# A change to a kernel

A Trainium2 kernel in Tile. Each change is traced through the code before it is run; then its result is given, and at the end why.

## The inputs

From the reference program:

~~~python
D_MODEL = 2048
BATCH = 1
SEQ = 256
DEPTH = 2
N_HEADS = 32
N_KV_GROUPS = 4
HEADS_PER_GROUP = N_HEADS // N_KV_GROUPS
D_K = 96
D_V = 64
CMP_BLOCK = 32
CMP_STRIDE = 16
CMP_HIDDEN = 256
SLC_BLOCK = 64
N_SLC = 16
WINDOW = 512
Q_BLOCK = 128
N_BUCKETS = 32
MAX_DISTANCE = 128
POOL_WINDOWS = (2, 4, 8, 16)
N_POOL_GROUPS = len(POOL_WINDOWS)
POOL_GROUP = D_MODEL // N_POOL_GROUPS
D_FF = -(-8 * D_MODEL // (3 * 256)) * 256
EPS = 1e-6
NEG_INF = -1e30
FORCE_SCORE = 1e9
N_NSA_LAYERS = (DEPTH + 1) // 2
N_POOL_LAYERS = DEPTH // 2
Q_WIDTH = N_HEADS * D_K
K_WIDTH = N_KV_GROUPS * D_K
V_WIDTH = N_KV_GROUPS * D_V
GATE_WIDTH = 3 * N_HEADS
NSA_SPLITS = (Q_WIDTH, K_WIDTH, V_WIDTH, K_WIDTH, V_WIDTH, K_WIDTH, V_WIDTH, GATE_WIDTH)
NSA_PROJ = sum(NSA_SPLITS)
kernel_name = 'nsa_pool_interleaved_hybrid'
_drawn_inputs = setup_inputs
def setup_inputs(seed: int = 0) -> dict:
    key = jax.random.key(seed)
    ks = jax.random.split(key, 24)
    A, P = N_NSA_LAYERS, N_POOL_LAYERS
    return {
        'x': _normal(ks[0], (BATCH, SEQ, D_MODEL), 1.0),
        'norm_mix': 1.0 + _normal(ks[1], (DEPTH, D_MODEL), 0.02),
        'norm_ffn': 1.0 + _normal(ks[2], (DEPTH, D_MODEL), 0.02),
        'norm_final': 1.0 + _normal(ks[3], (D_MODEL,), 0.02),
        'rel_bias': _normal(ks[4], (N_BUCKETS, N_HEADS), 0.2),
        'nsa_w_in': _normal(ks[5], (A, D_MODEL, NSA_PROJ), D_MODEL ** -0.5),
        'nsa_pos_k': _normal(ks[6], (A, CMP_BLOCK, D_K), 0.1),
        'nsa_pos_v': _normal(ks[7], (A, CMP_BLOCK, D_V), 0.1),
        'nsa_ck_w1': _normal(ks[8], (A, CMP_BLOCK * D_K, CMP_HIDDEN), (CMP_BLOCK * D_K) ** -0.5),
        'nsa_ck_b1': _normal(ks[9], (A, CMP_HIDDEN), 0.01),
        'nsa_ck_w2': _normal(ks[10], (A, CMP_HIDDEN, D_K), CMP_HIDDEN ** -0.5),
        'nsa_cv_w1': _normal(ks[11], (A, CMP_BLOCK * D_V, CMP_HIDDEN), (CMP_BLOCK * D_V) ** -0.5),
        'nsa_cv_b1': _normal(ks[12], (A, CMP_HIDDEN), 0.01),
        'nsa_cv_w2': _normal(ks[13], (A, CMP_HIDDEN, D_V), CMP_HIDDEN ** -0.5),
        'nsa_w_out': _normal(ks[14], (A, N_HEADS * D_V, D_MODEL), (N_HEADS * D_V) ** -0.5),
        'pool_w_in': _normal(ks[15], (P, D_MODEL, D_MODEL), D_MODEL ** -0.5),
        'pool_w_grp': _normal(ks[16], (P, N_POOL_GROUPS, POOL_GROUP, POOL_GROUP), POOL_GROUP ** -0.5),
        'pool_scale': 1.0 + _normal(ks[17], (P, D_MODEL), 0.1),
        'pool_w_out': _normal(ks[18], (P, D_MODEL, D_MODEL), D_MODEL ** -0.5),
        'ffn_w_gu': _normal(ks[19], (DEPTH, D_MODEL, 2 * D_FF), D_MODEL ** -0.5),
        'ffn_w_down': _normal(ks[20], (DEPTH, D_FF, D_MODEL), D_FF ** -0.5),
    }
def setup_inputs(seed=0):
    import zlib
    import numpy as np
    out = dict(_drawn_inputs(seed))
    spreads = {}
    factors = {'norm_mix': 3.778,
     'norm_ffn': 2.997,
     'norm_final': 8.66,
     'nsa_pos_k': 8.0,
     'nsa_ck_b1': 25.108,
     'nsa_cv_b1': 32.206,
     'nsa_pos_v': 3.08}
    for name, (base, spread) in spreads.items():
        noise = np.random.default_rng([zlib.crc32(name.encode()), seed]).standard_normal(out[name].shape)
        drawn = base * np.exp(spread * noise) if base else spread * noise
        out[name] = __import__('jax').numpy.asarray(drawn.astype(out[name].dtype))
    for name, factor in factors.items():
        out[name] = (out[name] * factor).astype(out[name].dtype)
    return out
~~~

## The kernel

This version passes the check below.

~~~python
import math
from contextlib import ExitStack, nullcontext
from itertools import chain
import numpy as np
import concourse.bass as bass
import concourse.tile as tile
from concourse import mybir
from concourse.masks import make_identity
F32 = mybir.dt.float32
F32R = mybir.dt.float32r
AF = mybir.ActivationFunctionType
OP = mybir.AluOpType
AX = mybir.AxisListType
P = 128
D = 2048
S = 256
KC = D // P
NH = 32
G = 4
HG = NH // G
DK = 96
DV = 64
CB = 32
CS = 16
CH = 256
NC = S // CS - 1
DFF = 5632
FT = DFF // P
EPS = 1e-6
NEG = -1e30
WINDOWS = (2, 4, 8, 16)
GROUPS = (3, 2, 1, 0)
BEHIND = 2
LATE = 6
BLK = 1024
VG = 304
QT = NH // 4 * 3
KQ = CS // 4
N5 = 512
NJ = D // N5
FJ = DFF // N5
F1 = 3 * P
XW = S + F1
GC = G * CS
_c = 0
COLS = {}
for _n, _w in (
    ("g_mix1", KC), ("g_ffn0", KC), ("g_ffn1", KC), ("scale", KC), ("b1k", 2),
    ("b1v", 2), ("posk", 6 * KQ), ("posv", CS), ("w2k", 2 * DK), ("w2v", 2 * DV),
    ("valid", 2 * CS), ("tbl", NH), ("onehot", S),
):
    COLS[_n] = (_c, _c + _w)
    _c += _w
NSMALL = _c
def nsa_pool_trunk(ctx, tc, first, xn, small, band, gfin, w_qk, w_vg, w1k, w1v, w_o,
                   p_in, p_grp, p_out, gu, down, out):
    nc = tc.nc
    ctx.enter_context(nc.allow_non_contiguous_dma(reason="overlapping rows of the bias"))
    cst = ctx.enter_context(tc.tile_pool(name="cst", bufs=1))
    wp = ctx.enter_context(tc.tile_pool(name="wp", bufs=3))
    xgp = ctx.enter_context(tc.tile_pool(name="xgp", bufs=1))
    tmp = ctx.enter_context(tc.tile_pool(name="tmp", bufs=2))
    mm = ctx.enter_context(tc.tile_pool(name="mm", bufs=2, space=bass.MemoryType.PSUM))
    RAW, SPL = 5, 3
    OFF = 24
    stream = []
    def blocks(w, width, sizes, off=0):
        k0 = 0
        for n in sizes:
            stream.append((w[:, k0 * width:(k0 + n) * width], n * width, off))
            k0 += n
    def tiles(w, n, sizes):
        for j in range(n):
            blocks(w[j], P, sizes, OFF)
    tiles(w_qk, 8, (8, 8))
    VB = (3, 3, 3, 3, 2, 2)
    blocks(w_vg[0], VG, VB)
    blocks(w_vg[1], VG, VB)
    large = stream[:]
    del stream[:]
    blocks(w1k, CH, (4,) * 6)
    blocks(w1v, CH, (4,) * 4)
    small_blocks = stream[:]
    del stream[:]
    for i, b in enumerate(large):
        stream.append(b)
        if 8 <= i < 14 or 16 <= i < 20:
            stream.append(small_blocks.pop(0))
    tiles(w_qk[8:], QT, (8, 8))
    def wide(w, n, kc):
        for j in range(n):
            blocks(w[j], N5, (2,) * (kc // 2))
    wide(w_o, NJ, KC)
    wide(gu[0], 2 * FJ, KC)
    wide(down[0], NJ, FT)
    for i, g in enumerate(GROUPS):
        wide(p_in[g:g + 1], 1, KC)
        if i:
            blocks(p_grp[GROUPS[i - 1]], BLK, (1, 1), OFF)
    mark = len(stream)
    wide(p_out, NJ, KC)
    late = stream[:]
    del stream[mark + LATE:], late[:mark + LATE]
    blocks(p_grp[GROUPS[-1]], BLK, (1, 1), OFF)
    stream += late
    wide(gu[1], 2 * FJ, KC)
    wide(down[1], NJ, FT)
    PARK = KC // 4
    parked = {}
    tail = stream[-PARK:]
    del stream[-PARK:]
    last = len(stream) - (NJ * FT // 2 - PARK)
    for i, b in enumerate(tail):
        parked[last + 8 + 9 * i] = i
        stream.insert(last + 8 + 9 * i, b)
    raws, parts = {}, {}
    state = {"dma": 0, "split": 0, "used": 0, "acc": 0, "more": None, "turn": 4}
    def emit_dma(b):
        src, n, _ = stream[b]
        t = wp.tile([P, BLK], F32, name="wraw", bufs=RAW)
        raws[b] = t
        return nc.sync.dma_start(t[:, :n], src)
    def split_tiles(off):
        return [wp.tile([P, BLK + 64], F32R, name=n, bufs=SPL)[:, off:off + BLK]
                for n in ("whi", "wlo")]
    def emit_split(b):
        _, n, off = stream[b]
        t = raws.pop(b)
        if b in parked:
            for c in range(2):
                hi, lo = xg[4 * parked[b] + 2 * c:4 * parked[b] + 2 * c + 2]
                w = t[:, c * N5:(c + 1) * N5]
                nc.scalar.activation(hi, w, AF.Copy)
                nc.vector.tensor_tensor(lo, w, hi.bitcast(F32), op=OP.subtract)
            return
        hi, lo = split_tiles(off)
        nc.scalar.activation(hi[:, :n], t[:, :n], AF.Copy)
        state["lo"] = nc.vector.tensor_tensor(lo[:, :n], t[:, :n], hi[:, :n].bitcast(F32),
                                              op=OP.subtract).ins
        parts[b] = (hi, lo)
    def ahead(b):
        while state["split"] < min(len(stream), b + SPL):
            while state["dma"] <= state["split"]:
                emit_dma(state["dma"])
                state["dma"] += 1
            emit_split(state["split"])
            state["split"] += 1
        while state["dma"] < min(len(stream), b + RAW):
            emit_dma(state["dma"])
            state["dma"] += 1
    later = []
    def some(n=None):
        with tc.issue_after(state["lo"]):
            for f in later[:n]:
                f()
        del later[:n]
    def next_block(beside=0):
        while True:
            b = state["used"]
            ahead(b)
            state["used"] += 1
            if b not in parked:
                some(beside)
                return parts.pop(b)
    def bank(own=False):
        i = state["acc"]
        state["acc"] += 1
        if state["more"] is None or own or i % state["turn"] == 0:
            return mm.tile([P, 512], F32, name="acc")
        return state["more"].tile([P, 512], F32, name="acc")
    def product(ps, hi, lo, x, first, last):
        nc.tensor.matmul(ps, hi, x[:, :S], start=first, stop=False)
        nc.tensor.matmul(ps, hi, x[:, S:], start=False, stop=False)
        nc.tensor.matmul(ps, lo, x[:, :S], start=False, stop=last)
    def gemm(rhs, sizes=(8, 8), others=None):
        ps = bank()[:, :S]
        k, n = 0, sum(sizes)
        for s in sizes:
            hi, lo = next_block()
            for i in range(s):
                product(ps, hi[:, i * P:(i + 1) * P], lo[:, i * P:(i + 1) * P], rhs[k],
                        k == 0, k == n - 1)
                k += 1
            if others is not None:
                next(others)
        return ps
    def wide_steps(rhs, own=False, apart=0, beside=0, between=None):
        ps = [bank(own) for _ in range(2)]
        n = len(rhs)
        def step(k, hi, lo, t, a=0, b=N5, o=None, first=0):
            xa, xb = (rhs[k][:, i * S + t * P:i * S + (t + 1) * P] for i in range(2))
            o = ps[t][:, a:b] if o is None else o
            nc.tensor.matmul(o, xa, hi[:, a:b], start=k == first, stop=False)
            nc.tensor.matmul(o, xa, lo[:, a:b], start=False, stop=False)
            state["mm"] = nc.tensor.matmul(o, xb, hi[:, a:b], start=False, stop=k == n - 1).ins
        for k in range(n - apart):
            if between is not None and k == 2 * LATE:
                some()
                between()
            yield
            if k % 2 == 0:
                w = next_block(beside)
            for t in range(2):
                step(k, *(a[:, k % 2 * N5:(k % 2 + 1) * N5] for a in w), t)
        some()
        half = N5 // 2
        if apart:
            ps.append(bank()[:, :half])
        for t, a, b in ((0, 0, N5), (1, 0, half), (1, half, N5)):
            own = {"o": ps[-1], "first": n - apart} if a else {}
            if apart:
                with tc.issue_after(state["mm"]):
                    for i in range(apart):
                        step(n - apart + i, *xg[2 * i:2 * i + 2], t, a, b, **own)
        return ps
    def rest_of(steps):
        while True:
            try:
                next(steps)
            except StopIteration as e:
                return e.value
    def wide_gemm(*args, **kw):
        return rest_of(wide_steps(*args, **kw))
    sm = cst.tile([P, NSMALL], F32, name="sm")
    eps = cst.tile([P, 1], F32, name="eps")
    def col(name, i=None, p=P):
        a, b = COLS[name]
        return sm[:p, a:b] if i is None else sm[:p, a + i:a + i + 1]
    ident = cst.tile([P, P], F32, name="ident")
    make_identity(nc, ident)
    ones = cst.tile([P, P + P // 4], F32, name="ones")[:, :P]
    nc.vector.memset(ones, 1.0)
    nc.scalar.activation(eps, ones[:, 0:1], AF.Copy, scale=EPS)
    xg = [xgp.tile([P, 2 * S], F32R, name=f"xg{c}") for c in range(KC)]
    rst = xgp.tile([P, S], F32, name="rst")
    rcol = xgp.tile([P, 2], F32, name="rcol")
    def spread(c, x, gain):
        f = col(gain, c) if isinstance(gain, str) else gain
        nc.scalar.activation(xg[c][:, :S], x, AF.Copy, scale=f)
        nc.vector.scalar_tensor_tensor(xg[c][:, S:], x, f, xg[c][:, :S].bitcast(F32),
                                       op0=OP.mult, op1=OP.subtract)
    def row_scale(sums):
        tot = tmp.tile([P, 2], F32, name="tot")
        a = tmp.tile([P, 2], F32, name="na")
        t = tmp.tile([P, 2], F32, name="nt")
        nc.vector.tensor_reduce(tot, sums, axis=AX.X, op=OP.add)
        nc.scalar.activation(t, tot, AF.Sqrt, scale=1.0 / D, bias=eps)
        nc.vector.tensor_scalar(a, tot, 1.0 / D, EPS, op0=OP.mult, op1=OP.add)
        nc.vector.reciprocal(rcol, t)
        nc.vector.scalar_tensor_tensor(t, rcol, -0.5, rcol, op0=OP.mult, op1=OP.mult)
        nc.vector.tensor_tensor(t, t, a, op=OP.mult)
        nc.vector.scalar_tensor_tensor(rcol, t, 1.5, rcol, op0=OP.add, op1=OP.mult)
    at = ctx.enter_context(ExitStack())
    ap = at.enter_context(tc.tile_pool(name="ap", bufs=1, reuse_waits="tile"))
    kt = {a: ap.tile([DK, G, 528], F32R, name=f"kt{a}") for a in "hl"}
    vt = [ap.tile([P, 2, G, 2, DV], F32R, name=f"v{t}") for t in range(2)]
    vc = ap.tile([6 * CS, G, 2, P], F32R, name="vc")
    gall = ap.tile([P, 6 * NH], F32, name="gall")
    gates = gall[:, :4 * NH].rearrange("p (h k) -> p h k", k=4)
    gatec = gall[:, 4 * NH:].rearrange("p (t h) -> p t h", t=2)
    rq = ap.tile([P, 2], F32, name="rq")
    skew = tc.dram_tile([NH, 528], F32, name="skew")
    with tc.tile_pool(name="first", bufs=1, reuse_waits="tile") as fp, \
            tc.tile_pool(name="psF", bufs=6, space=bass.MemoryType.PSUM) as psF:
        state["more"] = psF
        warm = fp.tile([P, S], F32R, name="warm")
        nc.vector.memset(warm.bitcast(F32), 0.0)
        ps = psF.tile([P, 512], F32, name="acc")
        for _ in range(14):
            nc.tensor.matmul(ps[:, :S], warm[:, :P], warm, start=True, stop=True)
        wx = [fp.tile([P, KC + XW], F32, name="wx0")]
        gain0 = wx[0][:, :KC]
        xr = fp.tile([P, 2, D], F32, name="xr")
        ssq0 = fp.tile([P, 2, 2], F32, name="ssq0")
        quarters = [(t, i) for t in range(2) for i in range(2)]
        half = [slice(i * (D // 2), (i + 1) * (D // 2)) for i in range(2)]
        def load_rows(t, i):
            with tc.issue_after(state["wx"].ins):
                state["wx"] = nc.sync.dma_start(xr[:, t, half[i]], xn[t * P:(t + 1) * P, half[i]])
        def load_weights():
            with tc.issue_after(state["wx"].ins):
                state["wx"] = emit_dma(state["dma"])
                state["dma"] += 1
        w1 = []
        for k in range(KC):
            if k:
                wx.append(fp.tile([P, XW], F32, name="wx", bufs=12))
            n = wx[k].shape[1]
            o = KC + k * XW if k else 0
            cuts = (0, n) if k else (0, KC + S + P, n)
            for i, (a, b) in enumerate(zip(cuts, cuts[1:])):
                with tc.issue_after(state["wx"].ins) if k else nullcontext():
                    load = (nc.scalar if i else nc.sync).dma_start(wx[k][:, a:b],
                                                                   first[:, o + a:o + b])
                if k or i == 0:
                    state["wx"] = load
            spread(k, wx[k][:, n - XW:n - F1], gain0[:, k:k + 1])
            hi, lo = split_tiles(OFF)
            for a, b in ((0, P), (P, F1)) if k == 0 else ((0, F1),):
                t = wx[k][:, n - F1 + a:n - F1 + b]
                state["hi"] = nc.scalar.activation(hi[:, a:b], t, AF.Copy).ins
                nc.vector.tensor_tensor(lo[:, a:b], t, hi[:, a:b].bitcast(F32), op=OP.subtract)
            w1.append((hi, lo))
        load_weights()
        load_weights()
        for q in quarters:
            load_rows(*q)
        load_weights()
        load_weights()
        nc.sync.dma_start(sm, small)
        def heads(ps, j, dst):
            nc.vector.tensor_tensor(dst[:, j, :], ps[:DK], rst[:DK], op=OP.mult)
            nc.vector.tensor_tensor(dst[32 * j:32 * j + 32, 3, :], ps[DK:], rst[DK:], op=OP.mult)
        ps1 = [bank()[:, :S] for _ in range(3)]
        for k in range(KC):
            for j in range(3):
                hi, lo = (t[:, j * P:(j + 1) * P] for t in w1[k])
                product(ps1[j], hi, lo, xg[k], k == 0, k == KC - 1)
        ahead_of = gemm(xg)
        for t, i in quarters:
            sq = fp.tile([P, D // 2], F32, name="sq")
            with tc.issue_after(state["hi"]):
                nc.scalar.activation(sq, xr[:, t, half[i]], AF.Square,
                                     accum_out=ssq0[:, t, i:i + 1])
        row_scale(ssq0)
        ps = bank()[:, :S]
        for t in range(2):
            nc.tensor.transpose(ps[:, t * P:(t + 1) * P], rcol[:, t:t + 1].to_broadcast([P, P]),
                                ident)
        nc.scalar.activation(rst, ps, AF.Copy)
        nc.vector.tensor_scalar(rq, rcol, DK ** -0.5, None, op0=OP.mult)
        nc.gpsimd.memset(vc.bitcast(F32), 0.0)
        for a in "hl":
            nc.gpsimd.memset(kt[a][:, :, NC:CS].bitcast(F32), 0.0)
        rrow = fp.tile([NH, 528], F32, name="rrow")
        nc.gpsimd.memset(rrow, NEG)
        pr = bank()[:NH, :S]
        nc.tensor.matmul(pr, col("tbl", p=NH), col("onehot", p=NH), start=True, stop=True)
        nc.vector.tensor_copy(rrow[:, 271:271 + S], pr)
        nc.scalar.dma_start(skew, rrow)
        kab = fp.tile([P, 3 * KQ, GC + 2], F32, name="kab")
        vab = fp.tile([P, CS // 2, GC + 2], F32, name="vab")
        kv = kab.rearrange("p (m j) n -> p n m j", j=3)
        def block_rows(j):
            f = rst.rearrange("p (c m j) -> p c m j", m=KQ, j=4)
            ps = ps1[j].rearrange("p (c m j) -> p c m j", m=KQ, j=4)
            own, last = slice(j * CS, (j + 1) * CS), slice(3 * CS, 4 * CS)
            r = slice(32 * j, 32 * j + 32)
            nc.vector.tensor_tensor(kv[:DK, own], ps[:DK, :, :, :3], f[:DK, :, :, :3], op=OP.mult)
            nc.vector.tensor_tensor(kv[r, last], ps[DK:, :, :, :3], f[DK:, :, :, :3], op=OP.mult)
            for i in range(3):
                a = slice(32 * i, 32 * i + 32)
                nc.vector.tensor_tensor(kv[DK:, own, :, i], ps[a, :, :, 3], f[a, :, :, 3],
                                        op=OP.mult)
            nc.vector.tensor_tensor(kv[DK:, last, :, j], ps[DK:, :, :, 3], f[DK:, :, :, 3],
                                    op=OP.mult)
        def block_pairs(j, ps):
            f = rst.rearrange("p (c i k) -> p i c k", i=CS // 2, k=2)
            ps = ps.rearrange("p (c i k) -> p i c k", i=CS // 2, k=2)
            for g in range(2):
                a = slice(g * DV, (g + 1) * DV)
                o = (2 * j + g) * CS
                for k in range(2):
                    nc.vector.tensor_tensor(vab[k * DV:(k + 1) * DV, :, o:o + CS], ps[a, :, :, k],
                                            f[a, :, :, k], op=OP.mult)
        for t, name in ((kab, "posk"), (vab, "posv")):
            nc.gpsimd.tensor_copy(t[:, :, GC:], col(name).rearrange("p (i u) -> p i u", u=2))
        def sides(src, tag):
            n, w = src.shape[1:]
            t = fp.tile([P, n, 2, 2, GC], F32R, name="s" + tag)
            for o, m, to in ((0, GC - 1, 0), (GC, 1, GC - 1)):
                x = bass.AP(tensor=src.tensor, offset=src.offset + o,
                            ap=[list(src.ap[0]), [w, n], [1, 2], [1, m]])
                hi, lo = (t[:, :, :, a, to:to + m] for a in range(2))
                nc.scalar.activation(hi, x, AF.Copy)
                nc.vector.tensor_tensor(lo, x, hi.bitcast(F32), op=OP.subtract)
            return t
        fold = fp.tile([P, GC], F32, name="fold")
        nc.gpsimd.tensor_tensor(fold, ident[:, :GC], ident[:, GC:], op=OP.add)
        def hidden(ab, bias, tag):
            n = ab.shape[1]
            ps = bank()[:, :CH]
            for j in range(2 * n):
                if j % 4 == 0:
                    w = next_block()
                u, i = divmod(j, n)
                o = (j % 4) * CH
                hi, lo = (a[:, o:o + CH] for a in w)
                both = (ps, ab[:, i, u].rearrange("p a m -> p (a m)"), hi)
                one = (ps[:GC], ab[:, i, u, 0], lo)
                for a, b in enumerate((one, both) if j == 2 * n - 1 else (both, one)):
                    nc.tensor.matmul(*b, start=j == 0 and a == 0, stop=j == 2 * n - 1 and a == 1)
                if j % 4 == 3 and j < 2 * n - 1:
                    yield
            pre = fp.tile([P, CH], F32, name="pre" + tag)
            nc.scalar.activation(pre, ps, AF.Copy)
            yield
            turn = bank()
            hid = fp.tile([P, 2, GC], F32, name="hid" + tag)
            b = fp.tile([P, 2], F32, name="b" + tag)
            t2 = [turn[:, h * S:h * S + GC] for h in range(2)]
            for h, t in enumerate(t2):
                nc.tensor.matmul(t, pre[:, h * P:(h + 1) * P], fold, start=True, stop=True)
            for h, t in enumerate(t2):
                nc.vector.tensor_tensor(b[:, h:h + 1], t[:, GC - 1:], col(bias, h), op=OP.add)
                nc.scalar.activation(hid[:, h], t, AF.Gelu_apprx_tanh, bias=b[:, h:h + 1])
            return hid
        def block_keys():
            hk = yield from hidden(kab, "b1k", "k")
            pk = bank()[:DK, :GC]
            w2 = col("w2k").rearrange("p (h d) -> p h d", h=2)
            for h in range(2):
                nc.tensor.matmul(pk, w2[:, h], hk[:, h], start=h == 0, stop=h == 1)
            src = pk.rearrange("d (g n) -> d g n", g=G)[:, :, :NC]
            nc.scalar.activation(kt["h"][:, :, :NC], src, AF.Copy)
            nc.vector.tensor_tensor(kt["l"][:, :, :NC], src, kt["h"][:, :, :NC].bitcast(F32),
                                    op=OP.subtract)
        def block_values():
            hv = yield from hidden(vab, "b1v", "v")
            pv = bank()[:NC, :G * DV]
            w2 = col("w2v").rearrange("p (h d) -> p h d", h=2)
            for g in range(G):
                for h in range(2):
                    nc.tensor.matmul(pv[:, g * DV:(g + 1) * DV], hv[:, h, g * CS:g * CS + NC],
                                     w2[:, h], start=h == 0, stop=h == 1)
            src = pv.rearrange("n (g d) -> n g d", g=G)
            part = [fp.tile([NC, G, DV], F32R, name=f"vp{i}") for i in range(2)]
            nc.scalar.activation(part[0], src, AF.Copy)
            nc.vector.tensor_tensor(part[1], src, part[0].bitcast(F32), op=OP.subtract)
            for i, x in enumerate((0, 1, 0)):
                for e in range(2):
                    o = (2 * i + e) * CS
                    nc.sync.dma_start(vc[o:o + NC, :, e, :DV].bitcast(F32),
                                      part[x].bitcast(F32))
        small_ones = chain(block_keys(), block_values())
        kfs = []
        for br in range(2):
            kf = fp.tile([DK, G, S], F32, name="kf", bufs=2)
            for j in range(3):
                others = small_ones if br and j else None
                heads(gemm(xg, others=others) if br or j else ahead_of, j, kf)
                if br == 0:
                    with tc.issue_after(state["lo"]):
                        block_rows(j)
                elif j == 0:
                    kab = sides(kab, "kab")
                    nc.scalar.activation(fp.tile([P, 1], F32, name="early"), kab[:, 0, 0, 0, 0:1],
                                         AF.Gelu_apprx_tanh)
            kfs.append(kf)
        def key_parts(br):
            src = kfs[br].rearrange("d g (u s) -> d g u s", u=2)
            for u in range(2):
                o = CS + u * S + br * P
                dst = {a: kt[a][:, :, o:o + P] for a in "hl"}
                nc.scalar.activation(dst["h"], src[:, :, u], AF.Copy)
                nc.vector.tensor_tensor(dst["l"], src[:, :, u], dst["h"].bitcast(F32), op=OP.subtract)
        for j in range(2):
            block_pairs(j, gemm(xg, others=None if j else small_ones))
        vab = sides(vab, "vab")
        def row_values(br):
            ps = [bank()[:, :VG] for _ in range(2)]
            k = 0
            for n in VB:
                hi, lo = next_block()
                for i in range(n):
                    w = [a[:, i * VG:(i + 1) * VG] for a in (hi, lo)]
                    for t in range(2):
                        x = [xg[k][:, a * S + t * P:a * S + t * P + P] for a in range(2)]
                        nc.tensor.matmul(ps[t], x[0], w[0], start=k == 0, stop=False)
                        nc.tensor.matmul(ps[t], x[0], w[1], start=False, stop=False)
                        nc.tensor.matmul(ps[t], x[1], w[0], start=False, stop=k == KC - 1)
                    k += 1
                if k < KC:
                    yield
            src = [p[:, :G * DV].rearrange("s (g d) -> s g d", g=G) for p in ps]
            for t in range(2):
                hi, lo = (vt[t][:, br, :, a] for a in range(2))
                nc.scalar.activation(hi, src[t], AF.Copy, scale=rcol[:, t:t + 1])
                nc.vector.scalar_tensor_tensor(lo, src[t], rcol[:, t:t + 1], hi.bitcast(F32),
                                               op0=OP.mult, op1=OP.subtract)
            for t in range(2):
                sel, win = (gates[:, :, k - 2 * t] for k in (2, 3))
                places = ((0, 32, gatec[:, t, :]), (32, 48, sel[:, :16])) if br == 0 else (
                    (0, 16, sel[:, 16:]), (16, 48, win))
                for a, b, dst in places:
                    nc.scalar.activation(dst, ps[t][:, G * DV + a:G * DV + b], AF.Copy,
                                         scale=rcol[:, t:t + 1])
            yield
        for i, _ in enumerate(chain(row_values(0), row_values(1))):
            next(small_ones, None)
            if i in (2, 4):
                with tc.issue_after(state["lo"]):
                    key_parts(i // 2 - 1)
        for _ in small_ones:
            pass
        nc.scalar.activation(gall, gall, AF.Exp, scale=-1.0)
        nc.vector.tensor_scalar(gall, gall, 1.0, None, op0=OP.add)
        nc.vector.reciprocal(gall, gall)
    state["more"] = None
    op = ctx.enter_context(ExitStack())
    o_pool = op.enter_context(tc.tile_pool(name="o_pool", bufs=1, side="right", reuse_waits="tile"))
    oT = [o_pool.tile([P, 2 * S], F32R, name=f"oT{c}") for c in range(KC)]
    hp = at.enter_context(tc.tile_pool(name="hp", bufs=2, reuse_waits="tile"))
    psA = at.enter_context(tc.tile_pool(name="psA", bufs=1, space=bass.MemoryType.PSUM))
    bias = {}
    def load_bias(h):
        bias[h] = hp.tile([P, 400], F32, name="bias", bufs=3)
        nc.sync.dma_start(bias[h], bass.AP(tensor=skew.tensor, offset=skew.offset + h * 528,
                                           ap=[[1, P], [1, 400]]))
    def view(t, off, dims):
        return bass.AP(tensor=t.tensor, offset=t.offset + off, ap=[list(t.ap[0])] + dims)
    def scores(h, qs, pc):
        g, e = h // HG, h % 2
        ps = []
        for tok, c0, n in ((P, 0, 272), (P, 272, S), (0, 0, 272)):
            q = [qs[:, i, tok:tok + P] for i in range(2)]
            k = [kt[t][:, g, c0:c0 + n] for t in "hl"]
            o = psA.tile([P, 512], F32, name="ps_s", bufs=3)[:, :n]
            nc.tensor.matmul(o, q[0], k[0], start=True, stop=False)
            nc.tensor.matmul(o, q[0], k[1], start=False, stop=False)
            nc.tensor.matmul(o, q[1], k[0], start=False, stop=True)
            ps.append(o)
        b = bias.pop(h)
        if h + 3 < NH:
            load_bias(h + 3)
        p = hp.tile([P, 768], F32, name="prob", bufs=4)
        def logits(dst, src, t, c, dims):
            nc.vector.scalar_tensor_tensor(dst, src, rq[:, t:t + 1], view(b, 399 - c, dims),
                                           op0=OP.mult, op1=OP.add)
        two = [[0, 2], [-1, P]]
        logits(view(p, 0, [[S, 2], [1, P]]), ps[0][:, CS:], 1, 0, two)
        logits(pc[:, 1, e], ps[0][:, :CS], 1, CB - 1, [[-CS, CS]])
        logits(view(p, P, [[S, 2], [1, P]]), ps[1], 1, P, two)
        logits(p[:, 512:], ps[2][:, CS:], 0, P, two)
        logits(pc[:, 0, e], ps[2][:, :CS], 0, P + CB - 1, [[-CS, CS]])
        mx = hp.tile([P, 4], F32, name="mx")
        su = hp.tile([P, 4], F32, name="su")
        nc.vector.tensor_reduce(mx[:, 0:2], view(p, 0, [[S, 2], [1, S]]), axis=AX.X, op=OP.max,
                                negate=True)
        nc.vector.tensor_reduce(mx[:, 2:4], view(p, 512, [[P, 2], [1, P]]), axis=AX.X, op=OP.max,
                                negate=True)
        pieces = ((0, S), (S, S), (512, P), (640, P))
        for i, (o, n) in enumerate(pieces):
            nc.scalar.activation(p[:, o:o + n], p[:, o:o + n], AF.Exp, bias=mx[:, i:i + 1],
                                 accum_out=su[:, i:i + 1])
        nc.vector.reciprocal(su, su)
        nc.vector.tensor_tensor(su, su, gates[:, h, :], op=OP.mult)
        for i, (o, n) in enumerate(pieces[:2]):
            nc.scalar.activation(p[:, o:o + n], p[:, o:o + n], AF.Copy, scale=su[:, i:i + 1])
        low = view(p, 512, [[P, 2], [1, P]])
        nc.gpsimd.tensor_tensor(low, low, su[:, 2:, None].to_broadcast([P, 2, P]), op=OP.mult)
        return p
    def block_scores(h, pc):
        mx = hp.tile([P, 2, 2], F32, name="mxc")
        su = hp.tile([P, 2, 2], F32, name="suc")
        parts = hp.tile([P, 2, 3, 2, CS], F32R, name="pcp")
        def spread4(t):
            return t[:, :, :, None].to_broadcast([P, 2, 2, CS])
        nc.vector.tensor_reduce(mx, pc, axis=AX.X, op=OP.max, negate=True)
        nc.gpsimd.tensor_tensor(pc, pc, spread4(mx), op=OP.add)
        nc.scalar.activation(pc, pc, AF.Exp)
        nc.vector.tensor_reduce(su, pc, axis=AX.X, op=OP.add)
        nc.vector.reciprocal(su, su)
        nc.gpsimd.tensor_tensor(su, su, gatec[:, :, h:h + 2], op=OP.mult)
        nc.gpsimd.tensor_tensor(pc, pc, spread4(su), op=OP.mult)
        m = col("valid").rearrange("p (t n) -> p t n", t=2)
        nc.gpsimd.tensor_tensor(pc, pc, m[:, :, None, :].to_broadcast([P, 2, 2, CS]), op=OP.mult)
        x = pc.rearrange("p t e n -> p t (e n)")
        y = parts.rearrange("p t i e n -> p t i (e n)")
        nc.scalar.activation(y[:, :, :2], x[:, :, None, :].to_broadcast([P, 2, 2, 2 * CS]), AF.Copy)
        nc.gpsimd.tensor_tensor(y[:, :, 2], x, y[:, :, 0].bitcast(F32), op=OP.subtract)
        return parts
    def turned(p):
        ps = psA.tile([P, 512], F32, name="ps_t", bufs=2)
        for i, o in enumerate((512, 0, 640, S)):
            turn = nc.tensor.transpose(ps[:, i * P:(i + 1) * P], p[:, o:o + P], ident)
        state["turned"] = turn.ins
        th = hp.tile([P, 512], F32R, name="th", bufs=3)
        tl = hp.tile([P, 512], F32R, name="tl", bufs=3)
        nc.scalar.activation(th, ps, AF.Copy)
        nc.vector.tensor_tensor(tl, ps, th.bitcast(F32), op=OP.subtract)
        return th, tl
    def turned_rest(p2, pc):
        ps = psA.tile([P, 512], F32, name="ps_t", bufs=2)
        for i, (p, o) in enumerate(((p2[0], P), (p2[1], P), (p2[0], S + P), (p2[1], S + P))):
            nc.tensor.transpose(ps[:, i * P:(i + 1) * P], p[:, o:o + P], ident)
        th = hp.tile([P, 512], F32R, name="t1", bufs=2)
        tl = hp.tile([P, 512], F32R, name="t2", bufs=2)
        hi = nc.scalar.activation(th, ps, AF.Copy)
        lo = nc.vector.tensor_tensor(tl, ps, th.bitcast(F32), op=OP.subtract)
        state["rest"] = hi.ins, lo.ins
        ps = psA.tile([P, 512], F32, name="ps_t", bufs=2)
        for t in range(2):
            nc.tensor.transpose(ps[:6 * CS, t * P:(t + 1) * P],
                                pc[:, t].bitcast(F32).rearrange("p i e n -> p (i e n)"), ident)
        tcm = hp.tile([6 * CS, S], F32R, name="tcm", bufs=2)
        nc.scalar.activation(tcm, ps[:6 * CS, :S], AF.Copy)
        return th, tl, tcm
    def both_parts(br, g, t):
        return vt[t][:, br, g].rearrange("p a d -> p (a d)")
    def outputs(h, po, th, tl):
        g, e = h // HG, h % 2
        for br in range(2):
            for x in (th, tl):
                nc.tensor.matmul(po[:, e * S:(e + 1) * S], both_parts(br, g, 0),
                                 x[:, br * S:(br + 1) * S], start=not (e or br) and x is th,
                                 stop=False)
    def outputs_rest(h, po, th, tl, tcm):
        g = h // HG
        later_rows = po.rearrange("p (e t) -> p e t", e=2)[:, :, P:]
        for br in range(2):
            for x in (th, tl):
                nc.tensor.matmul(later_rows, both_parts(br, g, 1), x[:, br * S:(br + 1) * S],
                                 start=False, stop=False)
        for e in range(2):
            nc.tensor.matmul(po[:, e * S:(e + 1) * S], vc[:, g, e], tcm, start=False, stop=e == 1)
    for h in range(3):
        load_bias(h)
    for q in range(NH // 4):
        q3 = hp.tile([P, 3, 2, S], F32R, name="q3")
        q4 = hp.tile([DK, 2, S], F32R, name="q4")
        for j in range(3):
            ps = gemm(xg)
            nc.scalar.activation(q3[:, j, 0], ps, AF.Copy)
            nc.vector.tensor_tensor(q3[:, j, 1], ps, q3[:, j, 0].bitcast(F32), op=OP.subtract)
            nc.sync.dma_start(q4[32 * j:32 * j + 32].bitcast(F32), q3[DK:, j].bitcast(F32))
        for h in range(4 * q, 4 * q + 4, 2):
            pc = hp.tile([P, 2, 2, CS], F32, name="pc", bufs=3)
            p2 = [scores(i, q4 if i % 4 == 3 else q3[:DK, i % 4], pc) for i in (h, h + 1)]
            pc = block_scores(h, pc)
            po = psA.tile([P, 512], F32, name="ps_o")
            for e in range(2):
                outputs(h + e, po, *turned(p2[e]))
            outputs_rest(h, po, *turned_rest(p2, pc))
            low = hp.tile([DV, 512], F32, name="low", bufs=2)
            nc.scalar.activation(low, po[DV:], AF.Copy)
            both = hp.tile([P, S], F32, name="both", bufs=2)
            for e in range(2):
                r = slice(e * S, (e + 1) * S)
                nc.vector.tensor_tensor(both[e * DV:(e + 1) * DV], po[:DV, r], low[:, r], op=OP.add)
            o = oT[h // 2]
            nc.scalar.activation(o[:, :S], both, AF.Copy)
            nc.gpsimd.tensor_tensor(o[:, S:], both, o[:, :S].bitcast(F32), op=OP.subtract)
    at.close()
    xp = ctx.enter_context(tc.tile_pool(name="xp", bufs=1, reuse_waits="tile"))
    state["more"] = ctx.enter_context(tc.tile_pool(name="psB", bufs=6, space=bass.MemoryType.PSUM,
                                                   reuse_waits="tile"))
    xs = xp.tile([P, 2, D], F32, name="xs")
    ssq = xp.tile([P, 2, NJ], F32, name="ssq")
    for j in range(NJ):
        a = slice(j * N5, (j + 1) * N5)
        nc.sync.dma_start(xs[:, :, a], xn[:, a].rearrange("(t p) d -> p t d", t=2))
    flip = xp.tile([P, 4, S], F32, name="flip")
    def turned_squares(src, dst=flip):
        to = dst.rearrange("p c (t i s) -> i p t c s", t=2, i=4)
        of = src.rearrange("p t (c j s) -> j p t c s", c=4, j=4)
        for i in range(4):
            for j in range(4):
                a, b = (slice(32 * q, 32 * q + 32) for q in (i, j))
                later.append(lambda o=to[i][b], x=of[j][a]: nc.vector.transpose(o, x))
    def residual(j, ps, gain, gf=None):
        xc = [xs[:, t, j * N5:(j + 1) * N5] for t in range(2)]
        for t in range(2):
            nc.vector.tensor_tensor(xc[t], ps[t], xc[t], op=OP.add)
        for t in range(2):
            sq = xp.tile([P, N5], F32, name="sq", bufs=2)
            nc.scalar.activation(sq, xc[t], AF.Square, accum_out=ssq[:, t, j:j + 1])
        if gf is not None:
            for t in range(2):
                nc.gpsimd.tensor_tensor(xc[t], xc[t], gf[j], op=OP.mult)
            return
        turned_squares(xs[:, :, j * N5:(j + 1) * N5])
        for c in range(4 * j, 4 * j + 4):
            later.append(lambda c=c: spread(c, flip[:, c % 4], gain))
    def split_four(t):
        nc.scalar.activation(t[:, :, :S], flip, AF.Copy)
        nc.vector.tensor_tensor(t[:, :, S:], flip, t[:, :, :S].bitcast(F32), op=OP.subtract)
    def ffn(gain, fpool):
        hid4 = [fpool.tile([P, 4, 2 * S], F32R, name=f"hid{f}") for f in range(FJ)]
        hid = [hid4[c // 4][:, c % 4] for c in range(FT)]
        for f in range(FJ):
            pg = wide_gemm(xg, beside=2 if f else 4)
            if f == 0:
                row_scale(ssq)
            sg = [fpool.tile([P, N5], F32, name=f"sg{t}", bufs=1) for t in range(2)]
            for t in range(2):
                nc.scalar.activation(sg[t], pg[t], AF.Silu, scale=rcol[:, t:t + 1])
            pu = wide_gemm(xg, beside=2)
            h = fpool.tile([P, 2, N5], F32, name="h", bufs=2)
            for t in range(2):
                nc.vector.scalar_tensor_tensor(h[:, t], pu[t], rcol[:, t:t + 1], sg[t], op0=OP.mult,
                                               op1=OP.mult)
            turned_squares(h)
            later.append(lambda f=f: split_four(hid4[f]))
        gf = None
        if gain is None:
            gf = []
            nc.scalar.activation(fpool.tile([P, 1], F32, name="root"), sg[1][:, 0:1], AF.Sqrt,
                                 scale=0.0, bias=eps)
        for j in range(NJ - (gf is not None)):
            ps = wide_gemm(hid, beside=2)
            if gf == []:
                for i in range(0, NJ, 2):
                    g2 = fpool.tile([P, 2, N5], F32, name="h", bufs=2)
                    nc.sync.dma_start(g2, gfin[:, i * N5:(i + 2) * N5])
                    gf += [g2[:, 0], g2[:, 1]]
            residual(j, ps, gain, gf)
        if gf is not None:
            ps = wide_gemm(hid, apart=2 * PARK)
            for t in range(2):
                finish(t, ps[t], ps[2], gf[NJ - 1], fpool)
    def finish(t, ps, rest, g, pool):
        x = xs[:, t]
        part, half, a, r, u = (pool.tile([P, 1], F32, name=f"{n}{t}")
                               for n in ("part", "half", "a", "r", "u"))
        nc.vector.tensor_reduce(part, ssq[:, t, :NJ - 1], axis=AX.X, op=OP.add)
        last = ssq[:, t, NJ - 1:]
        q = N5 // 2
        def means():
            nc.vector.tensor_scalar(part, part, 1.0 / D, EPS, op0=OP.mult, op1=OP.add)
            nc.vector.tensor_scalar(half, part, -0.5, None, op0=OP.mult)
        if t == 0:
            means()
        for b, n in ((6, q), (7, q)) if t else ((6, N5),):
            if b == 7:
                nc.vector.tensor_tensor(part, part, last, op=OP.add)
                means()
                last = pool.tile([P, 1], F32, name="last")
            y = x[:, b * q:b * q + n]
            if b == 7:
                nc.vector.tensor_tensor(y, ps[:, q:], y, op=OP.add)
            nc.vector.tensor_tensor(y, rest if b == 7 else ps[:, :n], y, op=OP.add)
            sq = xp.tile([P, N5], F32, name="sq", bufs=2)
            nc.scalar.activation(sq[:, :n], y, AF.Square, accum_out=last)
        nc.scalar.activation(u, last, AF.Sqrt, scale=1.0 / D, bias=part)
        nc.vector.tensor_scalar(a, last, -0.5 / D, half, op0=OP.mult, op1=OP.add)
        nc.vector.reciprocal(r, u)
        nc.vector.scalar_tensor_tensor(u, r, r, a, op0=OP.mult, op1=OP.mult)
        nc.vector.scalar_tensor_tensor(r, u, 1.5, r, op0=OP.add, op1=OP.mult)
        for b, n in ((4, q), (5, q), (0, N5), (6, N5), (2, N5)):
            y = x[:, b * q:b * q + n]
            if b == 6:
                nc.vector.scalar_tensor_tensor(y, y, r, g, op0=OP.mult, op1=OP.mult)
            elif n == q:
                nc.vector.tensor_scalar(y, y, r, None, op0=OP.mult)
            else:
                nc.scalar.activation(y, y, AF.Copy, scale=r)
            (nc.scalar if b == 2 else nc.sync).dma_start(
                out[t * P:(t + 1) * P, b * q:b * q + n], y)
    one, two = (wide_steps(oT, own=j == 0, beside=4) for j in range(2))
    for _ in range(KC - 2):
        next(one)
    with tc.issue_after(state["turned"]):
        next(one)
    hi, lo = state["rest"]
    with tc.issue_after(hi), tc.issue_after(lo):
        next(one)
    state["acc"] += 1 - state["acc"] % state["turn"]
    for _ in range(3):
        next(two)
    with tc.issue_after(state["mm"]):
        one = rest_of(one)
    residual(0, one, "g_ffn0")
    residual(1, rest_of(two), "g_ffn0")
    for j in range(2, NJ):
        residual(j, wide_gemm(oT, beside=4), "g_ffn0")
    op.close()
    with tc.tile_pool(name="f0", bufs=1, reuse_waits="tile") as fpool:
        ffn("g_mix1", fpool)
    with tc.tile_pool(name="pl", bufs=1, reuse_waits="tile") as pl:
        bands = pl.tile([P, 4, 3 * P], F32R, name="bands")
        pooled4 = [pl.tile([P, 4, 2 * S], F32R, name=f"pooled{g}") for g in range(4)]
        mixed = [pl.tile([P, 2 * S], F32R, name=f"mixed{c}") for c in range(KC)]
        n = 4 * 3 * P
        raw = pl.tile([P, n + 64], F32, name="raw")[:, :n + 8]
        nc.sync.dma_start(raw, band)
        nc.gpsimd.tensor_copy(bands, raw[:, :n].rearrange("p (g t) -> p g t", g=4))
        def pool_group(g, first):
            ps = wide_gemm(xg, beside=4)
            if first:
                row_scale(ssq)
            uh = [pl.tile([P, N5], F32R, name=f"uh{t}", bufs=2) for t in range(2)]
            ul = [pl.tile([P, N5], F32R, name=f"ul{t}", bufs=2) for t in range(2)]
            for t in range(2):
                r = rcol[:, t:t + 1]
                nc.scalar.activation(uh[t], ps[t], AF.Copy, scale=r)
                nc.vector.scalar_tensor_tensor(ul[t], ps[t], r, uh[t].bitcast(F32), op0=OP.mult,
                                               op1=OP.subtract)
            ps = [bank() for _ in range(2)]
            sums = ((0, 0, 0), (1, 1, 0), (1, 2, 1))
            for t, i, s in sums:
                w = bands[:, g, i * P:(i + 1) * P]
                nc.tensor.matmul(ps[t], w, uh[s], start=i < 2, stop=False)
                nc.tensor.matmul(ps[t], w, ul[s], start=False, stop=i != 1)
            means = pl.tile([P, 2, N5], F32, name="means")
            for t in range(2):
                o = n + 2 * g + t
                nc.scalar.activation(means[:, t], ps[t], AF.Copy, scale=raw[:, o:o + 1])
            turned_squares(means)
            later.append(lambda: split_four(pooled4[g]))
        def mix_group(g):
            for b in range(2):
                hi, lo = next_block()
                for j in range(2):
                    c = 4 * g + 2 * b + j
                    ps = bank()[:, :S]
                    for k in range(4):
                        o = (4 * j + k) * P
                        product(ps, hi[:, o:o + P], lo[:, o:o + P], pooled4[g][:, k], k == 0, k == 3)
                    nc.scalar.activation(mixed[c][:, :S], ps, AF.Copy, scale=col("scale", c))
                    nc.vector.scalar_tensor_tensor(mixed[c][:, S:], ps, col("scale", c),
                                                   mixed[c][:, :S].bitcast(F32), op0=OP.mult,
                                                   op1=OP.subtract)
        for i, g in enumerate(GROUPS):
            pool_group(g, i == 0)
            if i:
                mix_group(GROUPS[i - 1])
                some(4)
        rhs = [mixed[4 * g + c] for g in GROUPS for c in range(4)]
        for j in range(NJ):
            last = None if j else lambda: mix_group(GROUPS[-1])
            residual(j, wide_gemm(rhs, beside=4, between=last), "g_ffn1")
    with tc.tile_pool(name="f1", bufs=1, reuse_waits="tile") as fpool:
        ffn(None, fpool)
def _buckets():
    n = np.arange(S)
    big = 16 + (np.log(np.maximum(n, 1).astype(np.float32) / np.float32(16))
                / np.float32(math.log(8.0)) * np.float32(16)).astype(np.int32)
    return np.where(n < 16, n, np.minimum(big, 31))
def _lay_out(i):
    f = np.float32
    def block(w):
        k, n = w.shape
        return np.ascontiguousarray(
            w.reshape(k // P, P, n // P, P).transpose(2, 1, 0, 3).reshape(n // P, P, -1))
    def wide(w):
        k, n = w.shape
        return np.ascontiguousarray(
            w.reshape(k // P, P, n // N5, N5).transpose(2, 1, 0, 3).reshape(n // N5, P, -1))
    def fours(w, width=DK):
        cols = []
        for q in range(w.shape[1] // (4 * width)):
            for j in range(3):
                cols.append(np.arange((4 * q + j) * width, (4 * q + j + 1) * width))
                cols.append((4 * q + 3) * width + np.arange(32 * j, 32 * j + 32))
        return w[:, np.concatenate(cols)]
    w = np.asarray(i["nsa_w_in"])[0]
    at = np.cumsum([0, NH * DK, G * DK, G * DV, G * DK, G * DV, G * DK, G * DV, 3 * NH])
    q, kc, vc, ks, vs, kw, vw, g = (w[:, a:b] for a, b in zip(at[:-1], at[1:]))
    a = {}
    a["w_qk"] = block(np.concatenate([fours(ks), fours(kw), vc, fours(q)], axis=1))
    xw = np.concatenate([np.asarray(i["x"])[0].T, fours(kc)], axis=1)
    a["first"] = np.ascontiguousarray(np.concatenate(
        [np.asarray(i["norm_mix"][0]).reshape(KC, P).T,
         xw.reshape(KC, P, XW).transpose(1, 0, 2).reshape(P, -1)], axis=1))
    vg = np.stack([np.concatenate([vs, g[:, :48]], 1), np.concatenate([vw, g[:, 48:]], 1)])
    a["w_vg"] = np.ascontiguousarray(
        vg.reshape(2, KC, P, VG).transpose(0, 2, 1, 3).reshape(2, P, KC * VG))
    w1k = np.asarray(i["nsa_ck_w1"])[0].reshape(2 * KQ, 4, DK, CH)
    w1k = np.concatenate([w1k[:, :3], w1k[:, 3].reshape(2 * KQ, 3, 32, CH)], axis=2)
    a["w1k"] = np.ascontiguousarray(w1k.reshape(6 * KQ, P, CH).transpose(1, 0, 2).reshape(P, -1))
    a["w1v"] = np.ascontiguousarray(
        np.asarray(i["nsa_cv_w1"])[0].reshape(CB // 2, P, CH).transpose(1, 0, 2).reshape(P, -1))
    a["w_o"] = wide(np.asarray(i["nsa_w_out"])[0])
    a["p_in"] = wide(np.asarray(i["pool_w_in"])[0])
    a["p_out"] = wide(
        np.asarray(i["pool_w_out"])[0].reshape(4, D // 4, D)[np.array(GROUPS)].reshape(D, D))
    grp = np.asarray(i["pool_w_grp"])[0]
    a["p_grp"] = np.stack([block(x).transpose(1, 0, 2).reshape(P, -1) for x in grp])
    gu = np.asarray(i["ffn_w_gu"])
    a["gu"] = np.stack([
        np.stack([wide(x[:, :DFF]), wide(x[:, DFF:])], 1).reshape(2 * FJ, P, -1) for x in gu])
    a["down"] = np.stack([wide(x) for x in np.asarray(i["ffn_w_down"])])
    a["xn"] = np.ascontiguousarray(np.asarray(i["x"])[0])
    a["gfin"] = np.ascontiguousarray(np.broadcast_to(np.asarray(i["norm_final"])[None], (P, D)))
    sm = np.zeros((P, NSMALL), f)
    def put(name, v):
        lo, hi = COLS[name]
        sm[:v.shape[0], lo:hi] = v
    def cols(v):
        return np.asarray(v).reshape(-1, P).T
    put("g_mix1", cols(i["norm_mix"][1]))
    for k in range(2):
        put(f"g_ffn{k}", cols(i["norm_ffn"][k]))
    put("scale", cols(i["pool_scale"][0]))
    put("b1k", cols(i["nsa_ck_b1"][0]))
    put("b1v", cols(i["nsa_cv_b1"][0]))
    pk = np.asarray(i["nsa_pos_k"])[0].reshape(2, KQ, 4, DK)
    pk = np.concatenate([pk[:, :, :3], pk[:, :, 3].reshape(2, KQ, 3, 32)], axis=3)
    put("posk", pk.transpose(3, 1, 2, 0).reshape(P, -1))
    put("posv", np.asarray(i["nsa_pos_v"])[0].reshape(2, CS // 2, P).transpose(2, 1, 0).reshape(P, -1))
    put("w2k", np.asarray(i["nsa_ck_w2"])[0].reshape(2, P, DK).transpose(1, 0, 2).reshape(P, -1))
    put("w2v", np.asarray(i["nsa_cv_w2"])[0].reshape(2, P, DV).transpose(1, 0, 2).reshape(P, -1))
    put("tbl", np.asarray(i["rel_bias"]))
    ends = np.arange(NC) * CS + CB - 1
    valid = np.zeros((P, 2, CS), f)
    for t in range(2):
        valid[:, t, :NC] = (t * P + np.arange(P))[:, None] >= ends
    put("valid", valid.reshape(P, -1))
    put("onehot", (_buckets()[None, :] == np.arange(NH)[:, None]).astype(f))
    a["small"] = sm
    s, t = np.arange(S)[:, None], np.arange(S)[None]
    many = np.stack([np.minimum(t[0] + 1, n) for n in WINDOWS]).astype(f)
    band = np.stack([((s <= t) & (s > t - n)) - (s == t) * m
                     for n, m in zip(WINDOWS, many)], 1).astype(f)
    a["band"] = np.ascontiguousarray(np.concatenate(
        [np.concatenate([band[:P], band[P:, :, P:]], 2).reshape(P, -1),
         (f(1) / many).reshape(4, 2, P).transpose(2, 0, 1).reshape(P, -1)], 1))
    return a
_INS = ["first", "xn", "small", "band", "gfin", "w_qk", "w_vg", "w1k", "w1v", "w_o", "p_in", "p_grp",
        "p_out", "gu", "down"]
def kernel(**inputs):
    import concourse.bacc as _bacc
    from concourse.bass_utils import run_bass_kernel_spmd as _run
    laid = _lay_out(inputs)
    nc = _bacc.Bacc("TRN2", target_bir_lowering=False, num_devices=1)
    arrays, args = {}, []
    for name in _INS:
        a = np.ascontiguousarray(laid[name])
        arrays[f"in_{name}"] = a
        args.append(nc.dram_tensor(f"in_{name}", a.shape, mybir.dt.from_np(a.dtype),
                                   kind="ExternalInput").ap())
    out = nc.dram_tensor("out_x", (S, D), F32, kind="ExternalOutput").ap()
    with tile.TileContext(nc, schedule_with_timeline_sim=True) as tc, ExitStack() as ctx:
        nsa_pool_trunk(ctx, tc, *args, out)
    r = _run(nc, [arrays], core_ids=[0])
    return np.asarray(r.results[0]["out_x"]).reshape(1, S, D)
~~~

## The check

Each version is built for the chip and then run in the instruction-level simulator with its race detector on. The run must end, and the outputs must be finite and agree with the reference within bounds. A version can fail by a data race, a semaphore race, a deadlock, NaN or inf, wrong values, a read of memory that it has not written, or a refusal by the build. The simulator fills memory that was never written with NaN and refuses most reads of bytes that still belong to an earlier tile. Tile gives a tile its slot at its first write; tiles of one tag take their slots in the order in which the code first writes them, while other ready work may be reordered; a deadlock over slots is found when the kernel is built. The race detector takes semaphore waits and drains, with what follows from them, as order. Queue order serves between TensorE's matmuls and transposes, except in the row-tile case below; on another engine it does not order a compute instruction's write after an earlier compute instruction's read, whatever the distance. It also counts as data races, when nothing orders them, two engines on one PSUM bank and 32-partition quadrant, reads included; two matmuls from different row tiles of one tiling mode into one bank and quadrant; and two Pool instructions in which different Q7 cores both read or both write the same 16 partitions, the cores being counted from each operand's start partition. A wait on an engine's compute instruction covers its earlier compute instructions. Most reads of SBUF or PSUM bytes last written under another tensor's name are refused, padding included.

## Change 1, to the kernel above

~~~diff
--- before.py
+++ after.py
@@ -172,14 +172,19 @@
         nc.tensor.matmul(ps, hi, x[:, :S], start=first, stop=False)
         nc.tensor.matmul(ps, hi, x[:, S:], start=False, stop=False)
         nc.tensor.matmul(ps, lo, x[:, :S], start=False, stop=last)
-    def gemm(rhs, sizes=(8, 8), others=None):
-        ps = bank()[:, :S]
+    def product_apart(ps, hi, lo, x, first, last):
+        nc.tensor.matmul(ps, hi, x, start=first, stop=False)
+        state["mm"] = nc.tensor.matmul(ps[:, :S], lo, x[:, :S], start=False, stop=last).ins
+    def gemm(rhs, sizes=(8, 8), others=None, apart=False):
+        ps = bank()
+        ps = ps if apart else ps[:, :S]
+        step = product_apart if apart else product
         k, n = 0, sum(sizes)
         for s in sizes:
             hi, lo = next_block()
             for i in range(s):
-                product(ps, hi[:, i * P:(i + 1) * P], lo[:, i * P:(i + 1) * P], rhs[k],
-                        k == 0, k == n - 1)
+                step(ps, hi[:, i * P:(i + 1) * P], lo[:, i * P:(i + 1) * P], rhs[k],
+                     k == 0, k == n - 1)
                 k += 1
             if others is not None:
                 next(others)
@@ -620,9 +625,13 @@
         q3 = hp.tile([P, 3, 2, S], F32R, name="q3")
         q4 = hp.tile([DK, 2, S], F32R, name="q4")
         for j in range(3):
-            ps = gemm(xg)
-            nc.scalar.activation(q3[:, j, 0], ps, AF.Copy)
-            nc.vector.tensor_tensor(q3[:, j, 1], ps, q3[:, j, 0].bitcast(F32), op=OP.subtract)
+            ps = gemm(xg, apart=True)
+            low = hp.tile([P, S], F32, name="qlow", bufs=2)
+            nc.scalar.activation(q3[:, j, 0], ps[:, :S], AF.Copy)
+            nc.vector.tensor_tensor(q3[:, j, 1], ps[:, :S], q3[:, j, 0].bitcast(F32),
+                                    op=OP.subtract)
+            nc.scalar.activation(low, ps[:, S:], AF.Copy)
+            nc.gpsimd.tensor_tensor(q3[:, j, 1], q3[:, j, 1].bitcast(F32), low, op=OP.add)
             nc.sync.dma_start(q4[32 * j:32 * j + 32].bitcast(F32), q3[DK:, j].bitcast(F32))
         for h in range(4 * q, 4 * q + 4, 2):
             pc = hp.tile([P, 2, 2, CS], F32, name="pc", bufs=3)
@@ -632,7 +641,7 @@
             for e in range(2):
                 outputs(h + e, po, *turned(p2[e]))
             outputs_rest(h, po, *turned_rest(p2, pc))
-            low = hp.tile([DV, 512], F32, name="low", bufs=2)
+            low = hp.tile([DV, 512], F32, name="low", bufs=1)
             nc.scalar.activation(low, po[DV:], AF.Copy)
             both = hp.tile([P, S], F32, name="both", bufs=2)
             for e in range(2):
~~~

### Trace

1. The diff by hunk.
 - `product_apart` is new: one 512-column matmul of `hi` against all of `x`, one 256-column matmul of `lo` against `x[:, :S]`, and a write to `state["mm"]`.
 - `gemm` gains `apart`; with it, `ps` is the whole `acc` bank and `step` is chosen.
 - The q loop reads both halves of `ps`, adds tag `qlow` ([128, 256] F32, bufs 2) in `hp`, and adds a Pool read-modify-write on `q3[:, j, 1]`.
 - Tag `low` goes from bufs 2 to bufs 1.

2. Shapes. `rhs` is `xg`, and each `xg[c]` is `[P, 2 * S]` = [128, 512] F32R. `hi[:, i * P:(i + 1) * P]` is 128×128. The output `ps` is [128, 512] F32, which is 2048 bytes. The Trainium skill's PSUM page limits one matmul to one 2 KiB bank, so 512 fp32 columns fill it exactly. Both operands are F32R in SBUF at partition 0. The shapes are legal.

3. Does accumulation stay right with `start` only on the wide matmul?
 - k = 0: `start=True` clears the bank's bits on four quadrants and writes columns 0–511. The `lo` matmul with `start=False` then adds onto columns 0–255, whose bits are set.
 - k = 7: both add.
 - k = 8: the second block from `next_block()` continues with `rhs[8]`.
 - k = 15: the wide matmul adds, and the `lo` one carries `stop=True`.
 No matmul with `stop=True` writes columns 256–511. The same PSUM page says `last_mm` has no observable effect, so those columns hold the sum of w_hi·x_lo. Columns 0–255 hold w_hi·x_hi + w_lo·x_hi. The three old products are all present, divided between two halves.

4. Other callers of `gemm`. Without `apart`, `ps[:, :S]` is taken and `step` is `product`, so arguments and order match the old body. `others` is untouched. The number of `bank()` calls is unchanged, so `state["acc"]` counts as before. Nothing moves there.

5. Does the new `state["mm"]` misdirect an ordering edge? Its readers are the `apart` branch of `wide_steps` and `with tc.issue_after(state["mm"])` around `rest_of(one)`. Before the latter, `next(two)` runs three times: the first trip stops at the yield, the second runs the k = 0 steps, and the third runs k = 1. Each step overwrites `state["mm"]`. In the final gemm, the `n - apart` loop overwrites it likewise. No reader sees the value from `product_apart`.

6. PSUM reads of the q loop, for j = 0. ACT copies `ps[:, :S]` to `q3[:, 0, 0]`. DVE subtracts, reading the same half and `q3[:, 0, 0]`, so it waits for ACT. ACT then copies `ps[:, S:]` to `low`. Could that ACT read meet the DVE read in the same bank and quadrants? There is no data dependency between these two, and disjoint columns still collide by the PSUM page. Both go through one `acc` tile, and Tile serializes any same-bank pair of two engines within a tensor, reads included. The DVE read precedes the ACT read in the code, so the ACT copy receives a wait on DVE. The next user of the `acc` slot waits for the tile's release, which depends on all accessors, the late ACT read included.

7. Pool instruction. `nc.gpsimd.tensor_tensor(q3[:, j, 1], q3[:, j, 1].bitcast(F32), low, op=OP.add)` has all operands in SBUF; `low` is the ACT copy, so Pool does not touch PSUM. Output F32R with F32 inputs is a form also written for `o[:, S:]`. Input and output are the same 256 elements in the same order, so each element is read before its own replacement. All operands start at partition 0 with 128 partitions, so core k covers 16k to 16k+15, as it does for the neighbouring Pool work in `scores`, `block_scores` and on `oT`. No two cores meet on one group of partitions.

8. Who writes before who reads? `q3[:, j, 1]` is written whole by DVE, then rewritten whole by Pool, under one tile name. `low` (tag `qlow`) is written whole by ACT. The DMA `q4[...]` from `q3[DK:, j]` is issued after the Pool add in the code, so it depends on Pool for part 1 and ACT for part 0. `scores` reads `q3[:DK, i % 4]` through TensorE, traced later and tracked against Pool. Every byte has a writer under its own name.

9. Slots of `qlow`: j = 0 takes slot 0, j = 1 slot 1, and j = 2 slot 0 after the Pool add of j = 0. At q = 1, j = 0 takes slot 1 after the Pool add of j = 1. Each release needs only earlier instructions. Across 24 uses there is no backward edge.

10. Can `low` with one buffer lock up? For pair n + 1, ACT writes `low` once both DVE adds of pair n have read it. Those adds need `po` of pair n and a `both` slot, freed by the ACT copy and Pool subtract of pair n − 2. None of them waits on anything of pair n + 1. `ps_o` is also single-buffered and is released after the same adds. This costs overlap only. The inner `low` in `scores` is a local view, and tag `qlow` differs from `low`, so no tag is shared.

11. Space. `qlow` adds 2 × 256 × 4 = 2048 bytes per partition. `low` gives up one buffer of 512 × 4 = 2048 bytes. The net is 0 bytes, so the passing total stands.

12. Values. Part 0 is the F32R rounding of the main sum. Part 1 is the F32R residual plus the small w_hi·x_lo sum, rounded again. Part 0 + part 1 equals the old sum up to rounding of the small part. `q4` copies the corrected part because its DMA follows the add.

13. Weighing. No fault was found. The riskiest new access is ACT's `nc.scalar.activation(low, ps[:, S:], AF.Copy)` beside DVE's read of `ps[:, :S]` in one bank; it closes because both reads lie in one `acc` tile, where Tile serializes same-bank pairs. The in-place Pool add is the second risk, closed by matching ranges and tracked dependencies. The forecast is that the version passes.

Verdict before the run: it passes the check (chance of passing: 88 in 100).

### Result

The version passed the check.

## Why change 1 passed

A near version was refused by the build:

~~~text
ValueError: Not enough space for pool "hp" with 67.1875 kb per partition, max_allocated=0 in MemoryType.SB. There was 63.75 kb per partition left
  Pool allocated at kernel.py:508
  line 932, in kernel: with tile.TileContext(nc, schedule_with_timeline_sim=True) as tc, ExitStack() as ctx:
~~~

From that version to this one:

~~~diff
--- before.py
+++ after.py
@@ -627,9 +627,10 @@
         for j in range(3):
             ps = gemm(xg, apart=True)
-            a, b = (hp.tile([P, S], F32, name=n) for n in ("qa", "qb"))
+            low = hp.tile([P, S], F32, name="qlow", bufs=2)
             nc.scalar.activation(q3[:, j, 0], ps[:, :S], AF.Copy)
-            nc.vector.tensor_tensor(a, ps[:, :S], q3[:, j, 0].bitcast(F32), op=OP.subtract)
-            nc.scalar.activation(b, ps[:, S:], AF.Copy)
-            nc.gpsimd.tensor_tensor(q3[:, j, 1], a, b, op=OP.add)
+            nc.vector.tensor_tensor(q3[:, j, 1], ps[:, :S], q3[:, j, 0].bitcast(F32),
+                                    op=OP.subtract)
+            nc.scalar.activation(low, ps[:, S:], AF.Copy)
+            nc.gpsimd.tensor_tensor(q3[:, j, 1], q3[:, j, 1].bitcast(F32), low, op=OP.add)
             nc.sync.dma_start(q4[32 * j:32 * j + 32].bitcast(F32), q3[DK:, j].bitcast(F32))
         for h in range(4 * q, 4 * q + 4, 2):
@@ -641,5 +642,5 @@
                 outputs(h + e, po, *turned(p2[e]))
             outputs_rest(h, po, *turned_rest(p2, pc))
-            low = hp.tile([DV, 512], F32, name="low", bufs=2)
+            low = hp.tile([DV, 512], F32, name="low", bufs=1)
             nc.scalar.activation(low, po[DV:], AF.Copy)
             both = hp.tile([P, S], F32, name="both", bufs=2)
~~~

The easiest break was SBUF space in `hp`, which opens with `bufs=2`. From the printed shapes, the passing kernel's `hp` tags, padded to 32 bytes, sum to 64704 bytes, or 63.1875 KiB, and the near version's message says 63.75 KiB is left. Only 576 bytes are spare.

The near version had tags `qa` and `qb`, two [128, 256] F32 buffers each, 4096 bytes in all, with `low` still at `bufs=2`. That gives 63.1875 + 4 = 67.1875 KiB, exactly the message's figure.

This version subtracts straight into `q3[:, j, 1]` and keeps one added tag, `qlow`, at 2048 bytes. `low = hp.tile([DV, 512], F32, name="low", bufs=1)` returns 2048 bytes, so the pool is back at 63.1875 KiB. Without that line `hp` would need 65.1875 KiB (not run).

The values hold because `q3[:, j, 1].bitcast(F32)` is read and rewritten over the same elements, `low` comes from ACT so Pool never touches PSUM, and the `q4` DMA follows the add. ACT's read of `ps[:, S:]` and DVE's read of `ps[:, :S]` share one `acc` tile, whose same-bank accesses Tile serializes. The deciding rule, that the pool must fit the space left, comes from the message.

On a chip. No chip run of this version is shown, and a pass in the simulator leaves that open.

The trace in hindsight. The forecast was right. Step 11 decided it: 2 × 256 × 4 = 2048 bytes added by `qlow`, 512 × 4 = 2048 bytes given up by `low`, net 0. Recounted: 8 × 3 = 24 uses of `qlow` in step 9, and the slot order given there. The third `next(two)` in step 5 does run k = 1. The pass settles, for the simulator, step 6's doubt about ACT and DVE reading one bank, and step 7's in-place Pool add. The successful build settles step 10's doubt about a lock over the single `low` buffer. Step 11 gave the net but not the margin, which is 576 bytes by the near version's message.

To carry over. When a change adds a scratch tag to a nearly full pool, multiply its padded bytes by its buffers (the pool's default if none is given) and set that against buffers removed in the same pool. When a buffer is cut to one, check that its release waits on nothing later.
